# A change to a kernel

A Trainium2 kernel in Tile for eight cores. Each change is traced through the code before it is run; then its result is given, and at the end why.

## The inputs

From the reference program:

~~~python
D_MODEL = 1024
BATCH = 1
SEQ = 512
DEPTH = 2
N_MIXERS = 2
CHUNK = 128
GMLP_WIDTH = 2 * D_MODEL
GMLP_GROUPS = 8
GMLP_GROUP_DIM = GMLP_WIDTH // GMLP_GROUPS
FOX_HEAD_DIM = 64
FOX_HEADS = D_MODEL // FOX_HEAD_DIM
FOX_WIDTH = FOX_HEADS * FOX_HEAD_DIM
Q_BLOCK = 128
D_FF = 4 * D_MODEL
N_GMLP = (DEPTH + 1) // 2
N_FOX = DEPTH // 2
RMS_EPS = 1e-6
LN_EPS = 1e-5
kernel_name = "hybrid_gmlp_fox_sqrelu_trunk"
_drawn_inputs = setup_float32
def setup_float32(seed: int = 0) -> dict:
    key = jax.random.key(0)
    ks = jax.random.split(key, 20)
    f32 = jnp.float32
    D, E, G, W, H, Dh = D_MODEL, GMLP_WIDTH, GMLP_GROUPS, FOX_WIDTH, FOX_HEADS, FOX_HEAD_DIM
    nrm = lambda k, shape, s: jax.random.normal(k, shape, f32) * s
    x = nrm(ks[0], (BATCH, SEQ, D), 1.0)
    gmlp_w_in = nrm(ks[1], (N_GMLP, D, 2 * E), D ** -0.5)
    gmlp_ln_g = 1.0 + nrm(ks[2], (N_GMLP, E), 0.02)
    gmlp_ln_b = nrm(ks[3], (N_GMLP, E), 0.02)
    gmlp_w_s = nrm(ks[4], (N_GMLP, G, CHUNK, CHUNK), CHUNK ** -0.5)
    gmlp_b_s = 1.0 + nrm(ks[5], (N_GMLP, G, CHUNK), 0.1)
    gmlp_w_out = nrm(ks[6], (N_GMLP, E, D), E ** -0.5)
    fox_w_in = nrm(ks[7], (N_FOX, D, 4 * W + H), D ** -0.5)
    fox_b_f = jnp.linspace(0.0, 4.0, H, dtype=f32)[None, :] + nrm(ks[8], (N_FOX, H), 0.1)
    fox_q_g = 1.0 + nrm(ks[9], (N_FOX, Dh), 0.02)
    fox_k_g = 1.0 + nrm(ks[10], (N_FOX, Dh), 0.02)
    fox_w_out = nrm(ks[11], (N_FOX, W, D), W ** -0.5)
    mix_norm_g = 1.0 + nrm(ks[12], (DEPTH, D), 0.02)
    mlp_norm_g = 1.0 + nrm(ks[13], (DEPTH, D), 0.02)
    mlp_w1 = nrm(ks[14], (DEPTH, D, D_FF), D ** -0.5)
    mlp_w2 = nrm(ks[15], (DEPTH, D_FF, D), D_FF ** -0.5)
    return {"x": x, "gmlp_w_in": gmlp_w_in, "gmlp_ln_g": gmlp_ln_g, "gmlp_ln_b": gmlp_ln_b,
            "gmlp_w_s": gmlp_w_s, "gmlp_b_s": gmlp_b_s, "gmlp_w_out": gmlp_w_out,
            "fox_w_in": fox_w_in, "fox_b_f": fox_b_f, "fox_q_g": fox_q_g, "fox_k_g": fox_k_g,
            "fox_w_out": fox_w_out, "mix_norm_g": mix_norm_g, "mlp_norm_g": mlp_norm_g,
            "mlp_w1": mlp_w1, "mlp_w2": mlp_w2}
def setup_float32(seed=0):
    import zlib
    import numpy as np
    out = dict(_drawn_inputs(seed))
    spreads = {}
    factors = {'gmlp_ln_g': 6.803,
     'gmlp_ln_b': 7.147,
     'fox_q_g': 8.0,
     'fox_k_g': 8.0,
     'mix_norm_g': 3.215}
    for name, (base, spread) in spreads.items():
        noise = np.random.default_rng([zlib.crc32(name.encode()), seed]).standard_normal(out[name].shape)
        drawn = base * np.exp(spread * noise) if base else spread * noise
        out[name] = __import__('jax').numpy.asarray(drawn.astype(out[name].dtype))
    for name, factor in factors.items():
        out[name] = (out[name] * factor).astype(out[name].dtype)
    return out
def setup_inputs():
    return {k: jnp.asarray(v).astype(jnp.bfloat16) for k, v in setup_float32(0).items()}
~~~

## The kernel

This version passes the check below.

~~~python
from concourse import bass, mybir
BF = mybir.dt.bfloat16
F32 = mybir.dt.float32
ALU = mybir.AluOpType
ACTF = mybir.ActivationFunctionType
AX = mybir.AxisListType
GROUPS = [list(range(8))]
NCH = 4
I32 = mybir.dt.int32
ALL8 = ("core_a", "core_b", "hbm")
def input_shard_spec():
    return {
        "gmlp_ln_g": (None, ALL8),
        "gmlp_ln_b": (None, ALL8),
        "gmlp_w_s": (None, ALL8, None, None),
        "gmlp_b_s": (None, ALL8, None),
        "gmlp_w_out": (None, ALL8, None),
        "fox_b_f": (None, ALL8),
        "fox_w_out": (None, ALL8, None),
        "mlp_w1": (None, None, ALL8),
        "mlp_w2": (None, ALL8, None),
    }
ORDER = (
    "A.0.0 A.1.0 Aq.0.0 Ax.1.0 Aq.1.0 Ax.0.0 Aq.3.0 B.0.0 A.2.0 A.3.0 Lg.0.0 Ax.3.0 C1.0.0 Ax.2.0 B.1.0 "
    "L1a.0.0 CSP.0.0 Aq.2.0 C1.1.0 B.3.0 L1b.0.0 CST.0.0 C1b.0.0 C1b.1.0 B.2.0 L2a.0.0 C2.0.0 L2b.0.0 "
    "C2.1.0 C3.0.0 C3.1.0 C1.2.0 C1b.2.0 C1.3.0 C4.0.2 C2.2.0 C1b.3.0 C4.1.2 C2.3.0 C3.2.0 C3.3.0 R0.0.0 "
    "C4.2.2 R0.1.1 C4.3.0 R0.2.1 LFa.0.0 TB.0.0 S0.0.1 M1.0.0 LFb.0.0 S0.1.1 M1.1.0 M1.2.0 M2.0.2 LFo.0.0 "
    "R0.3.1 FWa.0.0 S0.2.1 M2.2.2 R1.0.3 FWb.0.2 M2.1.0 S0.3.1 S1.0.2 R1.2.3 M1.3.0 L3a.0.0 F1.0.0 "
    "F1a.0.0 F1b.0.0 Fb.0.0 Fv.0.0 Fq.0.0 S1.2.0 M2.3.2 R1.1.3 F1.2.0 F1a.2.0 Fc1.0.0 Fc2.0.0 F1b.2.0 "
    "Fb.2.0 Fv.2.0 Fc3.0.0 Fc1.2.0 Fq.2.0 R1.3.0 S1.1.1 F2.0.0 Fc2.2.0 F2.2.0 S1.3.2 Fd1.0.0 W3a.0.0 "
    "F1.1.0 Fd2.0.0 F1a.1.0 Fd3.0.0 F1b.1.0 L3b.0.0 Fb.1.0 Fd4.0.0 Fc1.1.0 Fc2.1.0 Fv.1.0 Fc3.2.0 Fc3.1.0 "
    "Fq.1.0 Fd1.1.0 Fd2.1.0 F1.3.0 F1a.3.0 Fd1.2.0 L4a.0.0 Fd3.1.0 F1b.3.0 Fd4.1.0 Fb.3.0 Fd2.2.0 Fv.3.0 "
    "Fd3.2.0 W3b.0.1 Fq.3.0 Fe.0.0 Fc1.3.0 F2.1.0 Fd4.2.0 Fc2.3.0 F31.0.0 Fc3.3.0 Fe.1.0 F30.0.0 F30.1.0 "
    "F31.1.0 Fe.2.0 Fd1.3.0 L4b.0.0 F4.0.0 Fd2.3.0 Fd3.3.0 F4.1.2 Fr1.1.0 Fr0.1.0 Fr1.0.0 Fr0.0.0 Fd4.3.0 "
    "F30.2.0 F5.1.0 F5.0.0 F31.2.0 F6.1.1 Fe.3.0 F2.3.0 F6.0.0 F7.1.1 F4.2.2 Fr0.2.0 Fr1.2.0 F7.0.1 "
    "F30.3.0 F31.3.0 F5.2.0 R2.1.1 F6.2.1 F4.3.2 Fr0.3.0 R2.0.3 Nr.1.0 F7.2.1 Fr1.3.1 S2.1.0 F5.3.0 "
    "N1.1.0 S2.0.2 F6.3.1 R2.2.3 N1.0.0 Nr.0.0 F7.3.3 Nq.1.0 N2.1.2 S2.2.2 Nq.0.0 R2.3.3 N1.2.0 N2.0.3 "
    "Nq.2.0 R3.1.1 S2.3.2 N1.3.0 N2.2.2 Nq.3.0 Nr.3.0 OUT.1.0 N2b.3.0 Nr.2.0 N2a.3.1 R3.0.1 R3.2.0 "
    "R3a.3.0 R3b.3.1 OUT.0.0 OUT.2.0 OUTb.3.0 OUTa.3.0 "
)
def kernel(tc, ins, outs):
    nc = tc.nc
    V, S, G, PE, SY = nc.vector, nc.scalar, nc.gpsimd, nc.tensor, nc.sync
    out = outs[0]
    with (
        tc.sbuf_pool(name="w", bufs=1) as wp,
        tc.sbuf_pool(name="rx", bufs=1) as rp,
        tc.sbuf_pool(name="act", bufs=2) as ap_,
        tc.psum_pool(name="pa", bufs=4) as pa,
        tc.psum_pool(name="pb", bufs=4) as pb,
        tc.manual_schedule(),
    ):
        uid = [0]
        def one(shape, dt, name):
            return wp.tile(shape, dt, name=name)
        def psa(shape, dt=F32):
            uid[0] += 1
            return pa.tile(shape, dt, name=f"pa{uid[0]}", tag="a")
        def psb(shape, dt=F32):
            uid[0] += 1
            return pb.tile(shape, dt, name=f"pb{uid[0]}", tag="b")
        def tmp(shape, dt, tag, bufs=2):
            uid[0] += 1
            return ap_.tile(shape, dt, name=f"{tag}{uid[0]}", tag=tag, bufs=bufs)
        mm = PE.matmul
        SYNC = mybir.DependencyInfo(mybir.DependencyClass.Sync, mybir.DependencyReason.DATA)
        xt = [one([128, 1024], BF, f"xt{c}") for c in range(NCH)]
        rows = one([128, 128], BF, "rows")
        warm = one([128, 2], F32, "warm")
        onesm = one([128, 128], BF, "onesm")
        V.memset(warm[:], 0.0)
        V.memset(onesm[:], 1.0 / 1024)
        gin = one([128, 8, 512], BF, "gin")
        gin_src = ins["gmlp_w_in"][0].rearrange("(k p) f -> p k f", p=128)
        SY.dma_start(out=xt[0][:], in_=ins["x"][0, 0:128, :])
        SY.dma_start(out=rows[0:16, :], in_=ins["mix_norm_g"].rearrange("i (k p) -> (i k) p", p=128))
        S.activation(warm[:, 1:2], warm[:, 0:1], ACTF.Gelu_apprx_tanh)
        SY.dma_start(out=xt[1][:], in_=ins["x"][0, 128:256, :])
        sp_pid = SY.partition_id()
        ac_pid = S.partition_id()
        for q, eng, pid in ((1, S, ac_pid), (0, SY, sp_pid)):
            ks = slice(4 * q, 4 * q + 4)
            for j in range(2):
                eng.dma_start(out=gin[:, ks, 256 * j : 256 * j + 256], in_=gin_src[:, ks, bass.ds(pid * 256 + 2048 * j, 256)])
        for c in range(2, NCH):
            SY.dma_start(out=xt[c][:], in_=ins["x"][0, 128 * c : 128 * c + 128, :])
        ws_raw = one([128, 128], BF, "ws_raw")
        SY.dma_start(out=ws_raw[:], in_=ins["gmlp_w_s"][0, 0])
        lng = one([128, 256], BF, "lng")
        lnb = one([128, 256], BF, "lnb")
        SY.dma_start(out=lng[:], in_=ins["gmlp_ln_g"][0].partition_broadcast(128))
        SY.dma_start(out=lnb[:], in_=ins["gmlp_ln_b"][0].partition_broadcast(128))
        SY.dma_start(out=rows[34:35, :], in_=ins["gmlp_b_s"][0])
        SY.dma_start(out=rows[16:32, :], in_=ins["mlp_norm_g"].rearrange("i (k p) -> (i k) p", p=128))
        for h in range(2):
            SY.dma_start(out=rows[32:33, 64 * h : 64 * h + 64], in_=ins["fox_q_g"][0:1, :])
            SY.dma_start(out=rows[33:34, 64 * h : 64 * h + 64], in_=ins["fox_k_g"][0:1, :])
        gout = one([128, 2, 1024], BF, "gout")
        gout_src = ins["gmlp_w_out"][0].rearrange("(k p) f -> p k f", p=128)
        w1 = [one([128, 8, 512], BF, f"w1_{i}") for i in range(2)]
        w2 = [one([128, 4, 1024], BF, f"w2_{i}") for i in range(2)]
        fw = one([128, 8, 514], BF, "fw")
        fout = one([128, 1024], BF, "fout")
        bf_bc = one([128, 2], BF, "bf_bc")
        bf_half = one([128, 2], F32, "bf_half")
        fsrc = ins["fox_w_in"][0].rearrange("(k p) f -> p k f", p=128)
        last = {}
        def act(*args, **kw):
            last["act"] = S.activation(*args, **kw)
            return last["act"]
        def ld(o, i):
            d = SY.dma_start(out=o, in_=i)
            if "act" in last:
                tc.add_manual_dep(d.ins, last["act"].ins.name, SYNC, reason="pace the weight loads")
        def load_gout(c):
            for q in range(2):
                ld(gout[:, q], gout_src[:, q])
        def load_w1(i, h):
            sa = ins["mlp_w1"][i].rearrange("(k p) f -> p k f", p=128)
            for q in (2 * h, 2 * h + 1):
                ld(w1[i][:, 2 * q : 2 * q + 2, :], sa[:, 2 * q : 2 * q + 2, :])
        def load_w2(i, h):
            sb = ins["mlp_w2"][i].rearrange("(k p) f -> p k f", p=128)
            for q in (2 * h, 2 * h + 1):
                ld(w2[i][:, q], sb[:, q])
        def load_fw(h):
            if h == 0:
                ld(fw[:, :, 256:258], fsrc[:, :, bass.ds(sp_pid * 2 + 4096, 2)])
            for k in (4 * h, 4 * h + 2):
                for j in range(4):
                    ld(fw[:, k : k + 2, 128 * j + j // 2 * 2 : 128 * j + j // 2 * 2 + 128], fsrc[:, k : k + 2, bass.ds(sp_pid * 128 + 1024 * j, 128)])
        def load_fo(c):
            ld(bf_bc[:], ins["fox_b_f"][0].partition_broadcast(128))
            ld(fout[:], ins["fox_w_out"][0])
        loads = dict(
            Lg=load_gout,
            L1a=lambda c: load_w1(0, 0),
            L1b=lambda c: load_w1(0, 1),
            L2a=lambda c: load_w2(0, 0),
            L2b=lambda c: load_w2(0, 1),
            LFa=lambda c: load_fw(0),
            LFb=lambda c: load_fw(1),
            LFo=load_fo,
            L3a=lambda c: load_w1(1, 0),
            L3b=lambda c: load_w1(1, 1),
            L4a=lambda c: load_w2(1, 0),
            L4b=lambda c: load_w2(1, 1),
        )
        ident = one([128, 128], BF, "ident")
        identf = one([128, 128], F32, "identf")
        trif = one([128, 128], F32, "trif")
        cmask = one([128, 128], BF, "cmask")
        mhalf = one([128, 8], F32, "mhalf")
        wsm = one([128, 128], BF, "wsm")
        qT = [one([128, 128], BF, f"qT{c}") for c in range(NCH)]
        G.memset(ident[:], 0.0)
        G.affine_select(out=ident[:], in_=ident[:], pattern=[[-1, 128]], compare_op=ALU.not_equal, fill=1.0, base=0, channel_multiplier=1)
        V.memset(trif[:], 2.0)
        V.memset(cmask[:], 0.0)
        V.memset(mhalf[:], -0.5)
        V.tensor_copy(identf[:], ident[:])
        G.affine_select(out=trif[:], in_=trif[:], pattern=[[1, 128]], compare_op=ALU.is_ge, fill=0.0, base=0, channel_multiplier=-1)
        G.affine_select(out=cmask[:], in_=cmask[:], pattern=[[-1, 128]], compare_op=ALU.is_ge, fill=-1e30, base=0, channel_multiplier=1)
        dv_pid = V.partition_id()
        def keep_warm(n):
            spin = psa([128, 128])
            for _ in range(n):
                PE.matmul(spin[:], onesm[:], onesm[:], start=True, stop=True)
        keep_warm(24)
        cols = one([128, 40], F32, "cols")
        gmix0 = cols[:, 0:8]
        gmix1 = cols[:, 8:16]
        gmlp0 = cols[:, 16:24]
        gmlp1 = cols[:, 24:32]
        qg, kg, bs = cols[:, 32:33], cols[:, 33:34], cols[:, 34:35]
        def bc(ap2, shape):
            return ap2.unsqueeze(2).to_broadcast(shape)
        def bcm(ap2, shape):
            return ap2.unsqueeze(1).to_broadcast(shape)
        rs = {}
        ag = {}
        for s in range(4):
            for c in range(NCH):
                if (s, c) != (3, NCH - 1):
                    rs[s, c] = rp.tile([128, 8, 128], BF, name=f"rs{s}_{c}")
                    ag[s, c] = rp.tile([128, 1024], BF, name=f"ag{s}_{c}")
        rsh = [rp.tile([128, 8, 64], BF, name=f"rsh{q}") for q in range(2)]
        agh = [rp.tile([128, 8, 64], BF, name=f"agh{q}") for q in range(2)]
        st = [rp.tile([128, 8, 6], F32, name=f"st{c}") for c in range(NCH)]
        mr = {(s, c): rp.tile([128, 128], F32, name=f"mr{s}_{c}") for s in (1, 2) for c in range(NCH)}
        souts = [t[:] for t in (*rs.values(), *ag.values(), *st, *mr.values(), *rsh, *agh)]
        nsem = 34 + 3 * NCH
        xo = [one([128, 8, 16], F32, f"xo{c}") for c in range(NCH)]
        z = [one([128, 512], BF, f"z{c}") for c in range(NCH)]
        vt = [one([128, 128], BF, f"vt{c}") for c in range(NCH)]
        kT = one([128, 512], BF, "kT")
        cbn = one([128, 2, 512], F32, "cbn")
        wsT = one([128, 128], BF, "wsT")
        with tc.collective(replica_groups=GROUPS, shared_outs=souts, sems=nsem) as cc:
            sems = iter(cc.sems)
            def bcast(dst, src, pat, kind):
                sem = next(sems)
                inc = cc.remote_dma_broadcast_einops(dst, src, remote_sem=sem, **{kind: pat})
                cc.wait_inc(sem, inc, acquire=[dst])
            live = {}
            def cp(eng, o, i, scale=None):
                if eng == "a":
                    act(o, i, ACTF.Copy, **({} if scale is None else {"scale": scale}))
                elif scale is None:
                    V.tensor_copy(o, i)
                else:
                    V.tensor_scalar(o, i, scale, None, ALU.mult)
            PAIR = ("av", "va", "aa", "vv")
            def A(c, v):
                if c == 0:
                    ct = psa([128, 16], BF)
                    PE.transpose(ct[:], rows[0:16, :], ident[0:16, 0:16])
                    V.tensor_copy(cols[:, 0:16], ct[:])
                xps = psa([128, 4, 128], BF), psb([128, 4, 128], BF)
                for k in range(8):
                    PE.transpose(xps[k // 4][:, k % 4, :], xt[c][:, 128 * k : 128 * k + 128], ident[:])
                hT = tmp([128, 8, 128], BF, "hT", 3)
                V.tensor_tensor(hT[:, 0:4], xps[0][:], bc(gmix0[:, 0:4], [128, 4, 128]), ALU.mult)
                act(hT[:, 4:8], xps[1][:], ACTF.Copy)
                live["hT", c] = hT, xps
                if c == 0:
                    keep_warm(12)
                    for k in range(4, 8):
                        V.tensor_scalar(gin[:, k], gin[:, k], gmix0[:, k : k + 1], None, ALU.mult)
            def Aq(c, v):
                sq = tmp([128, 8, 128], BF, "snd2", 2)
                rstd = tmp([128, 1], F32, "rstdx", 4)
                act(sq[:].rearrange("p a b -> p (a b)"), xt[c][:], ACTF.Square, scale=1.0 / 32, accum_out=rstd[:])
                V.tensor_scalar(rstd[:], rstd[:], 1e-6, None, ALU.add)
                G.tensor_tensor(rstd[:], rstd[:], mhalf[:, 0:1], ALU.pow)
                live["rstd", c] = rstd
            def Ax(c, v):
                for q in range(2):
                    V.tensor_copy(xo[c][:, 4 * q : 4 * q + 4], live["hT", c][1][q][:, :, bass.ds(dv_pid * 16, 16)])
            def B(c, v):
                hT, rstd = live["hT", c][0], live["rstd", c]
                uv = psa([128, 512])
                for k in (4, 5, 6, 7, 0, 1, 2, 3):
                    mm(uv[:], hT[:, k, :], gin[:, k, :], start=(k == 4), stop=(k == 3))
                act(z[c][:], uv[:], ACTF.Gelu_apprx_tanh, scale=rstd[:])
                bst = tmp([128, 6], F32, "bst", 4)
                V.bn_stats(bst[:], z[c][:, 256:512])
                bcast(st[c][:], bst[:], "R p f -> S p R f", "repeat")
            def CSP(c, v):
                G.affine_select(out=wsm[:], in_=ws_raw[:], pattern=[[-1, 128]], compare_op=ALU.is_ge, fill=0.0, base=0, channel_multiplier=1)
            def CST(c, v):
                ct3 = psa([128, 36], BF)
                PE.transpose(ct3[:, 0:35], rows[0:35, :], ident[0:35, 0:35])
                V.tensor_copy(cols[:, 16:35], ct3[:, 16:35])
                V.tensor_scalar(qg, qg, 0.125, None, ALU.mult)
                wps = psa([128, 128], BF)
                PE.transpose(wps[:], wsm[:], ident[:])
                V.tensor_copy(wsT[:], wps[:])
            def evac_a2a(s, c, pA, pB, v):
                snd = tmp([128, 8, 8, 16], BF, "snd", 3)
                sv = snd[:].rearrange("p s d t -> p d s t")
                cp(PAIR[v][0], sv[:, 0:4], pA[:].rearrange("p d (s t) -> p d s t", s=8))
                cp(PAIR[v][1], sv[:, 4:8], pB[:].rearrange("p d (s t) -> p d s t", s=8))
                bcast(rs[s, c][:], snd[:].rearrange("p s d t -> p s (d t)"), "R p S f -> S p R f", "rearrange")
            def reduce_rs(s, c, v):
                if v:
                    t1 = tmp([128, 4, 128], BF, "t1", 1)
                    V.tensor_tensor(t1[:], rs[s, c][:, 0:4], rs[s, c][:, 4:8], ALU.add)
                    t2 = tmp([128, 2, 128], BF, "t2", 1)
                    V.tensor_tensor(t2[:], t1[:, 0:2], t1[:, 2:4], ALU.add)
                    y = tmp([128, 8, 16], F32, "yv")
                    V.tensor_tensor(y[:].rearrange("p d t -> p (d t)"), t2[:, 0], t2[:, 1], ALU.add)
                    return y[:]
                yp = psa([128, 128])
                for r in range(8):
                    mm(yp[:], ident[:], rs[s, c][:, r, :], start=(r == 0), stop=(r == 7))
                return yp[:].rearrange("p (d t) -> p d t", d=8)
            def send_x(s, c, a, b, op=ALU.add):
                h = tmp([128, 16, 8], BF, "h", 4)
                V.tensor_tensor(h[:].rearrange("p t d -> p d t"), a, b, op)
                bcast(ag[s, c][:].rearrange("p (r f) -> p r f", r=8), h[:].rearrange("p t d -> p (t d)"), "R p f -> S p R f", "repeat")
                return h
            def send_ms(s, c, h, v):
                m = tmp([128, 16], F32, "msend", 4)
                if v == 2:
                    ss = psa([128, 16, 8])
                    mm(ss[:], onesm[:], h[:], start=True, stop=True)
                    V.tensor_reduce(m[:], ss[:], AX.X, ALU.add)
                else:
                    ss = psa([128, 16])
                    for k in range(8):
                        mm(ss[:], onesm[:], h[:, :, k], start=(k == 0), stop=(k == 7))
                    cp("av"[v], m[:], ss[:])
                bcast(mr[s, c][:].rearrange("p (r t) -> p r t", r=8), m[:], "R p f -> S p R f", "repeat")
            def mean_sq(dst, s, c):
                mm(dst, mr[s, c][0:1, :], identf[0:1, 0:1], start=True, stop=True)
            def rhs(s, c, k):
                return ag[s, c][:].rearrange("p (n d) -> p d n", d=8)[:, k]
            def C1(c, v):
                mv = tmp([128, 2], F32, "mv", 4)
                V.bn_aggr(mv[:], st[c][:].rearrange("p r f -> p (r f)"))
                rv = tmp([128, 1], F32, "rv", 4)
                V.tensor_scalar(rv[:], mv[:, 1:2], 1e-5, None, ALU.add)
                G.tensor_tensor(rv[:], rv[:], mhalf[:, 0:1], ALU.pow)
                live["mv", c] = mv, rv
            def C1b(c, v):
                v1 = tmp([128, 256], F32, "v1", 2)
                V.scalar_tensor_tensor(v1[:], z[c][:, 256:512], live["mv", c][0][:, 0:1], lng[:], ALU.subtract, ALU.mult)
                live["v1", c] = v1
            def C2(c, v):
                v1, rv = live["v1", c], live["mv", c][1]
                vn = tmp([128, 256], BF, "vn", 3)
                V.scalar_tensor_tensor(vn[:], v1[:], rv[:], lnb[:], ALU.mult, ALU.add)
                sp = psa([128, 256])
                mm(sp[:], wsT[:], vn[:], start=True, stop=True)
                live["sp", c] = sp
            def C3(c, v):
                o = tmp([128, 256], BF, "o")
                V.scalar_tensor_tensor(o[:], live["sp", c][:], bs, z[c][:, 0:256], ALU.add, ALU.mult)
                ops = psa([128, 2, 128], BF)
                for j in range(2):
                    PE.transpose(ops[:, j, :], o[:, 128 * j : 128 * j + 128], ident[:])
                oT = tmp([128, 2, 128], BF, "oT", 3)
                cp("av"[v], oT[:], ops[:])
                live["oT", c] = oT
            def C4(c, v):
                oT = live["oT", c]
                pp = [psb([128, 4, 128]) for _ in range(2)]
                for d in range(8):
                    for k in range(2):
                        mm(pp[d // 4][:, d % 4, :], gout[:, k, 128 * d : 128 * d + 128], oT[:, k, :], start=(k == 0), stop=(k == 1))
                evac_a2a(0, c, *pp, v)
            def R0(c, v):
                y = reduce_rs(0, c, v)
                V.tensor_tensor(xo[c][:], xo[c][:], y, ALU.add)
                send_x(0, c, xo[c][:], bc(gmlp0, [128, 8, 16]), ALU.mult)
                sq = tmp([128, 8, 16], BF, "sqo", 4)
                act(sq[:], xo[c][:], ACTF.Square)
                live["sq", c] = sq
            def S0(c, v):
                r2 = tmp([128, 16], F32, "r2", 4)
                if v:
                    ss = psa([128, 8, 16])
                    mm(ss[:], onesm[:], live["sq", c][:], start=True, stop=True)
                    V.tensor_reduce(r2[:], ss[:].rearrange("p d t -> p t d"), AX.X, ALU.add)
                    V.tensor_scalar(r2[:], r2[:], 1e-6, None, ALU.add)
                else:
                    ss = psa([128, 16])
                    for k in range(8):
                        mm(ss[:], onesm[:], live["sq", c][:, k, :], start=(k == 0), stop=(k == 7))
                    V.tensor_scalar(r2[:], ss[:], 1e-6, None, ALU.add)
                V.reciprocal(r2[:], r2[:])
                live["r2", c] = r2
            def fold(w, g, q, v):
                for j, eng in enumerate(("vvva", "vvaa", "aaaa", "vvvv")[v]):
                    k = 4 * q + j
                    cp(eng, w[:, k], w[:, k], g[:, k : k + 1])
            def FWb(c, v):
                fold(fw, gmix1, 1, v)
                V.tensor_scalar(bf_half[:], bf_bc[:], 0.5, None, ALU.mult)
            def m1(s, i, c):
                hp = psa([128, 4, 128])
                for f in range(4):
                    for k in range(8):
                        mm(hp[:, f, :], w1[i][:, k, 128 * f : 128 * f + 128], rhs(s, c, k), start=(k == 0), stop=(k == 7))
                r = tmp([128, 8, 64], BF, "relu", 2)
                act(r[:].rearrange("p a b -> p (a b)"), hp[:].rearrange("p a b -> p (a b)"), ACTF.Relu)
                a = tmp([128, 4, 128], BF, "sqr", 3)
                rv = r[:].rearrange("p a b -> p (a b)")
                V.tensor_tensor(a[:].rearrange("p a b -> p (a b)"), rv, rv, ALU.mult)
                live["a", s, c] = a
            def M1(c, v):
                m1(0, 0, c)
            def N1(c, v):
                m1(2, 1, c)
            def M2(c, v):
                a = live["a", 0, c]
                pp = [psb([128, 4, 128]) for _ in range(2)]
                for d in range(8):
                    for k in range(4):
                        mm(pp[d // 4][:, d % 4, :], w2[0][:, k, 128 * d : 128 * d + 128], a[:, k, :], start=(k == 0), stop=(k == 3))
                evac_a2a(1, c, *pp, v)
            def R1(c, v):
                y = reduce_rs(1, c, v // 2)
                y2 = tmp([128, 8, 16], F32, "y2", 3)
                V.tensor_tensor(y2[:], y, bcm(live["r2", c][:], [128, 8, 16]), ALU.mult)
                h = send_x(1, c, y2[:], xo[c][:])
                square(c, h, v % 2)
                V.tensor_tensor(xo[c][:], xo[c][:], y2[:], ALU.add)
            def square(c, h, v):
                sq = tmp([128, 16, 8], BF, "sqh", 4)
                if v:
                    V.tensor_tensor(sq[:], h[:], h[:], ALU.mult)
                else:
                    act(sq[:], h[:], ACTF.Square)
                live["sqh", c] = sq
            def S1(c, v):
                send_ms(1, c, live["sqh", c], v)
            def S2(c, v):
                send_ms(2, c, live["sqh", c], v)
            def F1(c, v):
                pq = psa([128, 258])
                for k in range(8):
                    mm(pq[:], rhs(1, c, k), fw[:, k, 0:258], start=(k == 0), stop=(k == 7))
                mc = psa([128, 1])
                mean_sq(mc[:], 1, c)
                pv = psa([128, 256])
                for k in range(8):
                    mm(pv[:], rhs(1, c, k), fw[:, k, 258:514], start=(k == 0), stop=(k == 7))
                live["pj", c] = pq, pv, mc
            def F1a(c, v):
                mc = live["pj", c][2]
                rh = tmp([128, 1], F32, "rh", 4)
                V.tensor_scalar(rh[:], mc[:], 4.0, 4e-6, ALU.mult, ALU.add)
                eq = tmp([128, 1], F32, "eq", 4)
                V.tensor_scalar(eq[:], mc[:], 1e-6, 1e-12, ALU.mult, ALU.add)
                G.tensor_tensor(rh[:], rh[:], mhalf[:, 0:1], ALU.pow)
                live["rh", c] = rh, eq
            def F1b(c, v):
                pq = live["pj", c][0]
                rq = tmp([128, 4], F32, "rq", 4)
                for j in range(4):
                    sq = tmp([128, 64], F32, "sqq", 2)
                    act(sq[:], pq[:, 64 * j : 64 * j + 64], ACTF.Square, scale=0.125, accum_out=rq[:, j : j + 1])
                V.tensor_scalar(rq[:], rq[:], live["rh", c][1][:], None, ALU.add)
                G.tensor_tensor(rq[:], rq[:], mhalf[:, 0:4], ALU.pow)
                live["rq", c] = rq
            def Fb(c, v):
                u = tmp([128, 2], F32, "u", 4)
                V.scalar_tensor_tensor(u[:], live["pj", c][0][:, 256:258], live["rh", c][0][:], bf_half[:], ALU.mult, ALU.add)
                e = tmp([128, 2], F32, "e", 4)
                V.scalar_tensor_tensor(e[:], u[:], -1.0, u[:], ALU.mult, ALU.min)
                act(e[:], e[:], ACTF.Exp, scale=2.0)
                live["u", c] = u, e
            def Fq(c, v):
                qn = tmp([128, 4, 64], F32, "qn", 2)
                V.tensor_tensor(qn[:], live["pj", c][0][:, 0:256].rearrange("p (j f) -> p j f", j=4), bc(live["rq", c][:], [128, 4, 64]), ALU.mult)
                live["qn", c] = qn
            def Fv(c, v):
                pv, rh = live["pj", c][1], live["rh", c][0][:]
                cp("av"[v], vt[c][:], pv[:, 0:128], rh)
                sg = tmp([128, 128], F32, "sg", 4)
                act(sg[:], pv[:, 128:256], ACTF.Tanh, scale=rh)
                live["sg", c] = sg
            def Fc1(c, v):
                e = live["u", c][1]
                nu = tmp([128, 2], F32, "nu", 4)
                V.scalar_tensor_tensor(nu[:], e[:], 6.0, e[:], ALU.add, ALU.mult)
                de = tmp([128, 2], F32, "de", 4)
                V.tensor_scalar(de[:], e[:], 8.0, 12.0, ALU.mult, ALU.add)
                live["nu", c] = nu, de
            def Fc2(c, v):
                de = live["nu", c][1]
                V.reciprocal(de[:], de[:])
            def Fc3(c, v):
                nu, de = live["nu", c]
                V.tensor_tensor(nu[:], nu[:], de[:], ALU.mult)
                E = tmp([128, 2], F32, "E", 4)
                act(E[:], nu[:], ACTF.Exp, scale=2.0)
                live["E", c] = E
            def Fd1(c, v):
                e, E = live["u", c][1], live["E", c]
                num = tmp([128, 2], F32, "num", 4)
                V.scalar_tensor_tensor(num[:], e[:], 1.0, E[:], ALU.add, ALU.subtract)
                den = tmp([128, 2], F32, "den", 4)
                V.scalar_tensor_tensor(den[:], e[:], 1.0, E[:], ALU.add, ALU.add)
                live["num", c] = num, den
            def Fd2(c, v):
                den = live["num", c][1]
                V.reciprocal(den[:], den[:])
                y0, u = live["nu", c][0], live["u", c][0]
                V.scalar_tensor_tensor(y0[:], u[:], 0.0, y0[:], ALU.min, ALU.subtract)
            def Fd3(c, v):
                num, den = live["num", c]
                V.tensor_tensor(num[:], num[:], den[:], ALU.mult)
            def Fd4(c, v):
                nl = tmp([128, 2], F32, "nl", 4)
                V.tensor_tensor(nl[:], live["num", c][0][:], live["nu", c][0][:], ALU.subtract)
                live["nl", c] = nl
            def F2(c, v):
                qn = live["qn", c]
                qkT = [psa([128, 128]) for _ in range(2)]
                for j in range(2):
                    PE.transpose(qkT[j][:], qn[:, 2 * j : 2 * j + 2, :].rearrange("p a b -> p (a b)"), identf[:])
                cp("va"[v], qT[c][:], qkT[0][:], qg)
                cp("av"[v], kT[:, 128 * c : 128 * c + 128], qkT[1][:], kg)
            def Fe(c, v):
                nl = live["nl", c]
                cb = psa([128, 2, 128])
                for h in range(2):
                    mm(cb[:, h, :], nl[:, h : h + 1].to_broadcast([128, 128]), trif[:], start=True, stop=True)
                dst = cbn[:, :, 128 * c : 128 * c + 128]
                if c == 0:
                    V.tensor_copy(dst, cb[:])
                else:
                    V.tensor_tensor(dst, cb[:], cbn[:, :, 128 * c - 1 : 128 * c].to_broadcast([128, 2, 128]), ALU.add)
            def F3(h, c):
                n = 128 * (c + 1)
                sc = psa([128, 512])
                hs = slice(64 * h, 64 * h + 64)
                mm(sc[:, 0:n], qT[c][hs, :], kT[hs, 0:n], start=True, stop=False)
                mm(sc[:, n - 128 : n], ident[:], cmask[:], start=False, stop=True)
                L = tmp([128, 512], F32, "L", 2)
                nm = tmp([128, 1], F32, "nm", 4)
                V.tensor_tensor_reduce(L[:, 0:n], sc[:, 0:n], cbn[:, h, 0:n], -1.0, 3e38, ALU.add, ALU.min, nm[:])
                P = tmp([128, 512], BF, "P", 4)
                rsum = tmp([128, 1], F32, "rsum", 8)
                act(P[:, 0:n], L[:, 0:n], ACTF.Exp, scale=-1.0, bias=nm[:], accum_out=rsum[:])
                live["P", h, c] = P, rsum
            def Fr(h, c, v):
                rsum = live["P", h, c][1]
                V.reciprocal(rsum[:], rsum[:])
                hs = slice(64 * h, 64 * h + 64)
                if ("sgr", c) not in live:
                    live["sgr", c] = tmp([128, 128], F32, "sgr", 4)
                if v:
                    V.tensor_scalar(live["sgr", c][:, hs], live["sg", c][:, hs], rsum[:], rsum[:], ALU.mult, ALU.add)
                else:
                    act(live["sgr", c][:, hs], live["sg", c][:, hs], ACTF.Identity, scale=rsum[:], bias=rsum[:])
            def F4(c, v):
                pts = []
                for h in range(2):
                    pt = psa([128, 4, 128], BF)
                    P = live["P", h, c][0]
                    for j in range(c + 1):
                        PE.transpose(pt[:, j, :], P[:, 128 * j : 128 * j + 128], ident[:])
                    PT = tmp([128, 4, 128], BF, "PT", 4)
                    cp(PAIR[v][h], PT[:, 0 : c + 1, :], pt[:, 0 : c + 1, :])
                    pts.append(PT)
                live["PT", c] = pts
            def F5(c, v):
                ot = psa([128, 128])
                og = tmp([128, 128], BF, "og", 3)
                for h in range(2):
                    hs = slice(64 * h, 64 * h + 64)
                    for j in range(c + 1):
                        mm(ot[:, hs], live["PT", c][h][:, j, :], vt[j][:, hs], start=(j == 0), stop=(j == c))
                V.tensor_tensor(og[:], ot[:], live["sgr", c][:], ALU.mult)
                live["og", c] = og
            def F6(c, v):
                ogp = psa([128, 128], BF)
                PE.transpose(ogp[:], live["og", c][:], ident[:])
                ogT = tmp([128, 128], BF, "ogT", 3)
                cp("av"[v], ogT[:], ogp[:])
                live["ogT", c] = ogT
            def F7(c, v):
                pp = [psb([128, 4, 128]) for _ in range(2)]
                for d in range(8):
                    mm(pp[d // 4][:, d % 4, :], fout[:, 128 * d : 128 * d + 128], live["ogT", c][:], start=True, stop=True)
                evac_a2a(2, c, *pp, v)
            def R2(c, v):
                y = reduce_rs(2, c, v // 2)
                square(c, send_x(2, c, y, xo[c][:]), v % 2)
            def Nq(c, v):
                mc = psa([128, 1])
                mean_sq(mc[:], 2, c)
                r2 = tmp([128, 1], F32, "r2n", 4)
                V.tensor_scalar(r2[:], mc[:], 1e-6, None, ALU.add)
                V.reciprocal(r2[:], r2[:])
                live["r2n", c] = r2
            def Nr(c, v):
                src = ag[2, c][:].rearrange("p (n d) -> p d n", d=8)
                if c < NCH - 1:
                    res = tmp([128, 128], BF, "res", 3)
                    V.tensor_copy(res[:].unsqueeze(1), src[:, bass.ds(dv_pid, 1)])
                    live["res", c] = res
                else:
                    sel = tmp([128, 64], BF, "sel", 1)
                    V.tensor_copy(sel[:], ident[:, bass.ds((dv_pid % 2) * 64, 64)])
                    live["sel"] = sel
                    for q in range(2):
                        res = tmp([128, 128], BF, f"resh{q}", 1)
                        V.tensor_copy(res[:].unsqueeze(1), src[:, bass.ds(dv_pid // 2 + 4 * q, 1)])
                        live["resh", q] = res
            def N2(c, v):
                a, r2 = live["a", 2, c], live["r2n", c]
                snd = tmp([128, 8, 128], BF, "snd2", 2)
                pp = [psb([128, 4, 128]) for _ in range(2)]
                for q in range(2):
                    for k in range(4):
                        mm(pp[q][:], a[:, k, :], w2[1][:, k, 512 * q : 512 * q + 512], start=(k == 0), stop=(k == 3))
                for q in range(2):
                    cp(PAIR[v][q], snd[:, 4 * q : 4 * q + 4], pp[q][:], r2[:])
                bcast(rs[3, c][:], snd[:], "R p S f -> S p R f", "rearrange")
            def R3(c, v):
                yp = psa([128, 128])
                mm(yp[:], live["res", c][:], ident[:], start=True, stop=False)
                for r in range(8):
                    mm(yp[:], ident[:], rs[3, c][:, r, :], start=False, stop=(r == 7))
                h = tmp([128, 128], BF, "hlast", 2)
                cp("av"[v], h[:], yp[:])
                bcast(ag[3, c][:].rearrange("p (r f) -> p r f", r=8), h[:], "R p f -> S p R f", "repeat")
            def N2h(q, c, v):
                a, r2 = live["a", 2, c], live["r2n", c]
                snd = tmp([128, 8, 64], BF, "relu", 2)
                pp = [psb([128, 4, 64]) for _ in range(2)]
                for b in range(2):
                    for k in range(4):
                        d0 = 512 * q + 256 * b
                        mm(pp[b][:], a[:, k, :], w2[1][:, k, d0 : d0 + 256], start=(k == 0), stop=(k == 3))
                for b in range(2):
                    cp(PAIR[v][b], snd[:, 4 * b : 4 * b + 4], pp[b][:], r2[:])
                bcast(rsh[q][:], snd[:], "R p S f -> S p R f", "rearrange")
            def R3h(q, c, v):
                yp = psa([128, 64])
                mm(yp[:], live["resh", q][:], live["sel"][:], start=True, stop=False)
                for r in range(8):
                    mm(yp[:], ident[:], rsh[q][:, r, :], start=False, stop=(r == 7))
                h = tmp([128, 64], BF, "hlasth", 2)
                cp("av"[v], h[:], yp[:])
                bcast(agh[q][:], h[:], "R p f -> S p R f", "repeat")
            def OUT(c, v):
                SY.dma_start(out=out[0, 128 * c : 128 * c + 128, :], in_=ag[3, c][:])
            def OUTh(q, c):
                SY.dma_start(out=out[0, 128 * c : 128 * c + 128, 512 * q : 512 * q + 512], in_=agh[q][:].rearrange("p r f -> p (r f)"))
            stages = dict(A=A, Aq=Aq, B=B, C1=C1, C2=C2, C3=C3, C4=C4, R0=R0, S0=S0, M1=M1, M2=M2, R1=R1)
            stages.update(F1=F1, F1a=F1a, F1b=F1b, S1=S1, S2=S2, Fb=Fb, Fq=Fq, Fv=Fv, Fc1=Fc1, Fc2=Fc2, Fc3=Fc3, Fd1=Fd1, Fd2=Fd2, Fd3=Fd3, Fd4=Fd4, CSP=CSP, Ax=Ax, C1b=C1b, Nr=Nr, CST=CST, F2=F2, Fe=Fe,  F4=F4, F5=F5, F6=F6, F7=F7)
            stages.update(R2=R2, Nq=Nq, N1=N1, N2=N2, R3=R3, OUT=OUT, FWb=FWb)
            stages["F30"] = lambda c, v: F3(0, c)
            stages["F31"] = lambda c, v: F3(1, c)
            stages["Fr0"] = lambda c, v: Fr(0, c, v)
            stages["Fr1"] = lambda c, v: Fr(1, c, v)
            stages["N2a"] = lambda c, v: N2h(0, c, v)
            stages["N2b"] = lambda c, v: N2h(1, c, v)
            stages["R3a"] = lambda c, v: R3h(0, c, v)
            stages["R3b"] = lambda c, v: R3h(1, c, v)
            stages["OUTa"] = lambda c, v: OUTh(0, c)
            stages["OUTb"] = lambda c, v: OUTh(1, c)
            stages["FWa"] = lambda c, v: fold(fw, gmix1, 0, v)
            stages["W3a"] = lambda c, v: fold(w1[1], gmlp1, 0, v)
            stages["W3b"] = lambda c, v: fold(w1[1], gmlp1, 1, v)
            stages["TB"] = lambda c, v: act(warm[:, 1:2], warm[:, 0:1], ACTF.Exp)
            stages.update({k: (lambda f: lambda c, v: f(c))(f) for k, f in loads.items()})
            items = ORDER.split()
            last_b = max(i for i, t in enumerate(items) if t[:2] == "B.")
            for i, item in enumerate(items):
                name, c, v = item.split(".")
                stages[name](int(c), int(v))
                if i == last_b:
                    keep_warm(12)
~~~

## The check

Each version is built for the chip and then run in the instruction-level simulator with its race detector on. The run must end, and the outputs must be finite and agree with the reference within bounds. A version can fail by a data race, a semaphore race, a deadlock, NaN or inf, wrong values, a read of memory that it has not written, or a refusal by the build. The simulator fills memory that was never written with NaN and refuses most reads of bytes that still belong to an earlier tile. Tile gives a tile its slot at its first write; tiles of one tag take their slots in the order in which the code first writes them, while other ready work may be reordered; a deadlock over slots is found when the kernel is built. The race detector takes semaphore waits and drains, with what follows from them, as order. Queue order serves between TensorE's matmuls and transposes, except in the row-tile case below; on another engine it does not order a compute instruction's write after an earlier compute instruction's read, whatever the distance. It also counts as data races, when nothing orders them, two engines on one PSUM bank and 32-partition quadrant, reads included; two matmuls from different row tiles of one tiling mode into one bank and quadrant; and two Pool instructions in which different Q7 cores both read or both write the same 16 partitions, the cores being counted from each operand's start partition. A wait on an engine's compute instruction covers its earlier compute instructions. Most reads of SBUF or PSUM bytes last written under another tensor's name are refused, padding included.

## Change 1, to the kernel above

~~~diff
--- before.py
+++ after.py
@@ -21,22 +21,22 @@
         "mlp_w2": (None, ALL8, None),
     }
 ORDER = (
-    "A.0.0 A.1.0 Aq.0.0 Ax.1.0 Aq.1.0 Ax.0.0 Aq.3.0 B.0.0 A.2.0 A.3.0 Lg.0.0 Ax.3.0 C1.0.0 Ax.2.0 B.1.0 "
-    "L1a.0.0 CSP.0.0 Aq.2.0 C1.1.0 B.3.0 L1b.0.0 CST.0.0 C1b.0.0 C1b.1.0 B.2.0 L2a.0.0 C2.0.0 L2b.0.0 "
-    "C2.1.0 C3.0.0 C3.1.0 C1.2.0 C1b.2.0 C1.3.0 C4.0.2 C2.2.0 C1b.3.0 C4.1.2 C2.3.0 C3.2.0 C3.3.0 R0.0.0 "
-    "C4.2.2 R0.1.1 C4.3.0 R0.2.1 LFa.0.0 TB.0.0 S0.0.1 M1.0.0 LFb.0.0 S0.1.1 M1.1.0 M1.2.0 M2.0.2 LFo.0.0 "
-    "R0.3.1 FWa.0.0 S0.2.1 M2.2.2 R1.0.3 FWb.0.2 M2.1.0 S0.3.1 S1.0.2 R1.2.3 M1.3.0 L3a.0.0 F1.0.0 "
-    "F1a.0.0 F1b.0.0 Fb.0.0 Fv.0.0 Fq.0.0 S1.2.0 M2.3.2 R1.1.3 F1.2.0 F1a.2.0 Fc1.0.0 Fc2.0.0 F1b.2.0 "
-    "Fb.2.0 Fv.2.0 Fc3.0.0 Fc1.2.0 Fq.2.0 R1.3.0 S1.1.1 F2.0.0 Fc2.2.0 F2.2.0 S1.3.2 Fd1.0.0 W3a.0.0 "
-    "F1.1.0 Fd2.0.0 F1a.1.0 Fd3.0.0 F1b.1.0 L3b.0.0 Fb.1.0 Fd4.0.0 Fc1.1.0 Fc2.1.0 Fv.1.0 Fc3.2.0 Fc3.1.0 "
-    "Fq.1.0 Fd1.1.0 Fd2.1.0 F1.3.0 F1a.3.0 Fd1.2.0 L4a.0.0 Fd3.1.0 F1b.3.0 Fd4.1.0 Fb.3.0 Fd2.2.0 Fv.3.0 "
-    "Fd3.2.0 W3b.0.1 Fq.3.0 Fe.0.0 Fc1.3.0 F2.1.0 Fd4.2.0 Fc2.3.0 F31.0.0 Fc3.3.0 Fe.1.0 F30.0.0 F30.1.0 "
-    "F31.1.0 Fe.2.0 Fd1.3.0 L4b.0.0 F4.0.0 Fd2.3.0 Fd3.3.0 F4.1.2 Fr1.1.0 Fr0.1.0 Fr1.0.0 Fr0.0.0 Fd4.3.0 "
-    "F30.2.0 F5.1.0 F5.0.0 F31.2.0 F6.1.1 Fe.3.0 F2.3.0 F6.0.0 F7.1.1 F4.2.2 Fr0.2.0 Fr1.2.0 F7.0.1 "
-    "F30.3.0 F31.3.0 F5.2.0 R2.1.1 F6.2.1 F4.3.2 Fr0.3.0 R2.0.3 Nr.1.0 F7.2.1 Fr1.3.1 S2.1.0 F5.3.0 "
-    "N1.1.0 S2.0.2 F6.3.1 R2.2.3 N1.0.0 Nr.0.0 F7.3.3 Nq.1.0 N2.1.2 S2.2.2 Nq.0.0 R2.3.3 N1.2.0 N2.0.3 "
-    "Nq.2.0 R3.1.1 S2.3.2 N1.3.0 N2.2.2 Nq.3.0 Nr.3.0 OUT.1.0 N2b.3.0 Nr.2.0 N2a.3.1 R3.0.1 R3.2.0 "
-    "R3a.3.0 R3b.3.1 OUT.0.0 OUT.2.0 OUTb.3.0 OUTa.3.0 "
+    "A.0.0 Ax.0.0 Aq.0.0 Aq.1.0 A.1.0 Ax.1.0 Aq.2.0 Aq.3.0 B.0.0 Lg.0.0 A.3.0 A.2.0 C1.0.0 Ax.3.0 B.1.0 "
+    "C1b.0.0 C1.1.0 L1a.0.0 CSP.0.0 B.2.0 C1b.1.0 L1b.0.0 Ax.2.0 C1.2.0 L2a.0.0 C1b.2.0 B.3.0 CST.0.0 "
+    "C2.0.0 L2b.0.0 TB.0.0 C2.2.0 C3.0.0 C3.2.1 C1.3.0 C4.0.2 C2.1.0 C4.2.2 C1b.3.0 C2.3.0 C3.1.0 C3.3.0 "
+    "R0.0.0 C4.1.2 R0.2.1 C4.3.0 LFa.0.0 S0.0.0 R0.1.1 M1.0.0 LFb.0.0 R0.3.1 M1.2.0 M2.0.1 S0.1.1 LFo.0.0 "
+    "S0.2.1 FWa.0.1 S0.3.1 M1.1.0 M2.2.1 R1.0.2 M2.1.2 S1.0.2 FWb.0.0 L3a.0.0 R1.2.3 M1.3.0 F1.0.0 "
+    "F1a.0.0 L3b.0.0 F1b.0.0 Fb.0.0 Fq.0.0 Fv.0.0 S1.2.2 M2.3.2 F1.2.0 R1.1.3 F1a.2.0 F1b.2.0 W3a.0.1 "
+    "Fb.2.0 Fc1.0.0 Fq.2.0 Fv.2.0 R1.3.0 S1.1.1 F2.2.0 W3b.0.0 Fc2.0.0 F2.0.1 Fc3.0.0 Fc1.2.0 S1.3.2 "
+    "F1.1.0 F1a.1.0 Fd1.0.0 Fc2.2.0 F1b.1.0 Fb.1.0 Fd2.0.0 Fd3.0.0 Fc3.2.0 Fv.1.0 Fc1.1.0 Fc2.1.0 Fc3.1.0 "
+    "Fq.1.0 Fd1.2.0 F1.3.0 Fd1.1.0 Fd4.0.0 F1a.3.0 Fd2.1.0 Fd2.2.0 F1b.3.0 Fb.3.0 Fd3.2.0 Fv.3.1 Fc1.3.0 "
+    "Fc2.3.0 Fd3.1.0 Fc3.3.0 Fq.3.0 Fd4.1.0 Fe.0.0 Fd1.3.0 F30.0.0 Fd4.2.0 L4a.0.0 F31.0.0 Fd2.3.0 Fe.1.0 "
+    "F2.1.0 Fr1.0.0 Fd3.3.0 Fe.2.0 F4.0.2 Fr0.0.0 L4b.0.0 F30.1.0 F31.1.0 F5.0.0 F31.2.0 Fd4.3.0 F6.0.1 "
+    "F4.1.1 Fr0.1.0 Fr1.1.0 F30.2.0 Fe.3.0 F2.3.1 F5.1.0 F7.0.1 F4.2.2 Fr0.2.0 Fr1.2.0 F6.1.1 F30.3.0 "
+    "F7.1.1 F31.3.0 F5.2.0 R2.0.1 Fr1.3.0 F6.2.1 F4.3.1 S2.0.0 R2.1.2 Fr0.3.1 F7.2.2 F5.3.0 N1.0.0 F6.3.0 "
+    "R2.2.2 S2.1.2 N1.1.0 F7.3.1 Nq.0.0 Nr.1.0 N2.0.3 S2.2.2 R2.3.3 N1.2.0 Nr.0.0 Nq.1.0 Nr.2.0 N2.1.0 "
+    "R3.0.1 N1.3.0 Nq.2.0 OUT.0.0 S2.3.2 Nr.3.0 R3.1.1 N2.2.1 Nq.3.0 OUT.1.0 N2b.3.1 N2a.3.0 R3.2.1 "
+    "R3b.3.0 R3a.3.0 OUT.2.0 OUTb.3.0 OUTa.3.0 "
 )
 def kernel(tc, ins, outs):
     nc = tc.nc
@@ -304,7 +304,7 @@
                 G.tensor_tensor(rv[:], rv[:], mhalf[:, 0:1], ALU.pow)
                 live["mv", c] = mv, rv
             def C1b(c, v):
-                v1 = tmp([128, 256], F32, "v1", 2)
+                v1 = tmp([128, 256], F32, "v1", 3)
                 V.scalar_tensor_tensor(v1[:], z[c][:, 256:512], live["mv", c][0][:, 0:1], lng[:], ALU.subtract, ALU.mult)
                 live["v1", c] = v1
             def C2(c, v):
~~~

### Trace

1. Hunks in order.
 - ORDER is replaced. The stage bodies stay; their sequence and some variant digits change. It touches the order of first writes in PSUM tags `a` (4 slots) and `b` (4), all `tmp` rings, the loads and the sends.
 - `v1` goes from 2 to 3 buffers: one more [128, 256] F32, 1024 bytes per partition.

2. Are all stages present and producers earlier? Front: Aq.0..3 all precede B.0. C1.c follows B.c, and C1b.2 follows C1.2. CSP precedes CST, which precedes C2.0 (`wsT`), C3.0 (`bs`) and R0.0 (`gmlp0`). R0.c follows C4.c for c = 0,2,1,3; S0.c precedes R1.c, which reads `live["r2", c]`. L1a/L1b precede M1.0, and L2a/L2b precede M2.0. All Gelu calls precede TB's Exp. Closed.

3. Middle and tail. LFa, then FWa; LFb and LFo, then FWb (it reads `bf_bc`); FWb, then F1.0. L3a and L3b precede W3a and W3b, and both precede N1.0. Each chunk has Fc1, Fc2, Fc3, Fd1, Fd2, Fd3, Fd4, Fe in that order: for chunk 3, Fd1.3, Fd2.3, Fd3.3, Fd4.3, Fe.3. F2.1 and Fe.1 precede F30.1; Fe.2 precedes F31.2; Fe.3 and F2.3 precede F30.3, so `kT[hs, 0:n]` and `cbn` are written. F5.3 follows Fr1.3, Fr0.3 and F4.3. L4a/L4b precede N2.0. Nq.c follows S2.c and precedes N2.c. Nr.0, Nr.1, Nr.2 precede their R3; Nr.3 precedes R3b and R3a. No `live` key is missing.

4. Can tag `a` deadlock? Numbering allocations from the first spin: 0 spin; A.0 takes 1 to 3 (`ct`, xps, spin); A.1 is 4, B.0 5, A.3 6, A.2 7, B.1 8, B.2 9, B.3 10, spin 11. Number 10 needs a slot free: Ax.3, the last reader of 6, is earlier. Number 11 needs one more: Ax.2, the last reader of 7, precedes B.3. CST takes 12 and 13; C2.0 14, C2.2 15, C3.0 16, C3.2 17, C2.1 18, C2.3 19. Number 18 needs sp 0, read in C3.0; 19 needs sp 2, read in C3.2. C3.1 and C3.3 are 20 and 21; R0.0 is 22 and needs sp 1, read in C3.1; S0.0 is 23 and needs sp 3, read in C3.3. All are earlier.

5. The long-lived F1 tiles: F1.0 is 32 to 34, S1.2 35, F1.2 36 to 38. These can have the slots of pq, mc, pv of chunk 0, whose readers F1a, F1b, Fb, Fq, Fv.0 all precede. R1.3 is 39; S1.1 is 40 and can have the slot of pq of chunk 2, after F1b.2, Fb.2, Fq.2. F2.2 takes 41 and 42, which can have the slots of mc and pv of chunk 2: F1a.2 and Fv.2 precede. F2.0 takes 43 and 44, S1.3 45, F1.1 46 to 48, F1.3 49 to 51. Number 50 can have the slot of pq 1, and Fq.1 precedes F1.3. Fe.0 is 52 and can have the slot of pv 1 (Fv.1 earlier); F30.0 is 53 and can have that of pq 3 (Fq.3 earlier); Fe.1 is 55 and can have that of pv 3 (Fv.3 earlier). Later `a` tiles are consumed inside their stage. No cycle.

6. Tag `b`: the four A tiles are read by `act` and Ax, all before C4.0. Every later pair is evacuated in its own stage. Closed.

7. The `v1` ring: C1b.0, C1b.1 and C1b.2 precede every C2. With two slots the third first write would wait on C2.0, which comes later. With 3 it fits, and C1b.3 follows C2.0, which frees slot 0. So the second hunk carries the first.

8. Other rings.
 - `hT` (3): the fourth, A.2, needs B.0, earlier.
 - `oT` (3): C3.3 needs C4.0, earlier.
 - `sqr` (3): M1.3 needs M2.0; N1.2 needs M2.3; N1.3 needs N2.0. All earlier.
 - `qn` (2): Fq.1 needs F2.2; Fq.3 needs F2.0. Both earlier.
 - `P` (4): F31.2 is fifth and needs F4.0; F30.3 is seventh and needs F4.1. Earlier.
 - `PT` (4): F4.2 needs F5.0; F4.3 needs F5.1. Earlier.
 - `og` and `ogT` (3): F5.3 needs F6.0; F6.3 needs F7.0. Earlier.
 - `sqh` (4): R2.0 needs S1.0.
 Closed.

9. Does the extra 1024 bytes fit? The Trainium skill gives about 208 KiB usable (224 less 16), 212992 bytes. Tiles pad to 32 bytes per partition.
 - `w`: xt 8192, rows 256, warm 32, onesm 256, gin 8192, ws_raw 256, lng+lnb 1024, gout 4096, w1 16384, w2 16384, fw 8224, fout 2048, bf_* 64, ident 256, identf 512, trif 512, cmask 256, mhalf 32, wsm 256, qT 1024, cols 160, xo 2048, z 4096, vt 1024, kT 1024, cbn 4096, wsT 256: 80960.
 - `rx`: rs and ag 61440, halves 4096, st 768, mr 4096: 70400.
 - `act`: hT 6144, snd2 4096, rstdx and bst 256, snd 6144, t1 1024, t2 512, yv 1024, h 1024, msend 256, mv and rv 256, v1 3072, vn 1536, o 1024, oT 1536, sqo 1024, r2 256, relu 2048, sqr 3072, y2 1536, sqh 1024, thirteen small 4-slot tags (rh, eq, rq, u, e, nu, de, E, num, den, nl, nm, r2n) 1664, sqq 512, qn 2048, sg 2048, L 4096, P 4096, rsum 256, sgr 2048, PT 4096, og 768, ogT 768, res 768, sel 128, resh 512, hlast 512, hlasth 256: 61440.
 Total 212800, only just under. It fits on these figures; a small reserve not printed could use up the margin.

10. New variant digits. S0.0.0 takes the eight-matmul branch: `live["sq", c][:, k, :]` is [128, 16], `ss` [128, 16], the same sum as the reduce branch. F2.x.1 puts qT on ScalarE with `scale=qg` and kT on VectorE with pointer `kg`. Fv.3.1 is a VectorE PSUM read with pointer `rh`. N2.2.1 swaps engines with `r2` as scale. C3.2.1, F4.1.1 and M2.0.1 swap copy engines. Every output is SBUF, each VectorE op has one PSUM tensor input, and GpSimd gets none. Fr0.3.1 computes sg*rsum + rsum, as the Identity form does. All legal and equal in value.

11. Races and semaphores. Each send takes its own semaphore: 4 (B) + 12 (a2a) + 12 (x) + 8 (ms) + 3 + 3 + 2 + 2 = 46 = `34 + 3 * NCH`. Every destination is written once, so no remote write meets an earlier read. The order is common to all cores, and `ld` depends only on an earlier activation. PSUM pools hold whole banks, so two live tiles never share one; within a tile the tile dependencies order two engines, and a tile on a reused slot waits for the earlier tile's last use. Each Pool stage spans partitions from 0, so Q7 core shares do not cross.

12. Weighing: the riskiest change is space, closed by 212800 against about 208 KiB with little slack; next is C1b.2 before C2.0, closed by `tmp([128, 256], F32, "v1", 3)`. No ordering fault stands. The forecast is a pass, with a build refusal for space the main residue.

Verdict before the run: it passes the check (chance of passing: 85 in 100).

### Result

The version passed the check.

## Why change 1 passed

A near version deadlocked:

~~~text
concourse.bass_interp.DeadlockException: Deadlock detected!
Tile v138_440 (needed by I-441, InstTensorScalarPtr from kernel.py::308) is waiting for a slot of tag 'v1' of pool 'act' (bufs=2); all of that tag's slots are held by v130_403, v135_427.
If the tiles on a line above must be live at the same time, raise bufs= for their tag or give some of them another tag.
Core 0, ins I-453, InstBNStats from kernel.py::247 deadlocked waiting for instruction I-441, InstTensorScalarPtr from kernel.py::308 to start in instruction I-453
[cut]
~~~

From that version to this one:

~~~diff
--- before.py
+++ after.py
@@ -305,5 +305,5 @@
                 live["mv", c] = mv, rv
             def C1b(c, v):
-                v1 = tmp([128, 256], F32, "v1", 2)
+                v1 = tmp([128, 256], F32, "v1", 3)
                 V.scalar_tensor_tensor(v1[:], z[c][:, 256:512], live["mv", c][0][:, 0:1], lng[:], ALU.subtract, ALU.mult)
                 live["v1", c] = v1
~~~

The easiest place to break was the `v1` ring. The new `ORDER` runs C1b.0, C1b.1 and C1b.2, then B.3, and only later C2.0. `C2` holds the only read of a `v1` tile, so three tiles are live before the first can be released. The line that keeps this right is `v1 = tmp([128, 256], F32, "v1", 3)`. C1b.3 is the fourth writer, and it comes after C2.0, which frees one slot.

The near version differs only in having 2 there. Its message says v138_440, needed by I-441 (`InstTensorScalarPtr`, the C1b write), waits for a `v1` slot while v130_403 and v135_427 hold both. The `InstBNStats` I-453, B.3's by the order, waits for I-441 to start. The releasing C2.0 read comes behind both in `ORDER`.

The old `ORDER` put C2.0 before C1b.2, which is why two slots were enough there. The deciding rule comes from the check's text, the message and `tc.manual_schedule()`: first writes of one tag go in code order, and where each engine keeps the written order, each needs a slot free by then. The third buffer adds 1024 bytes; by the printed shapes the total is 212800 against the skill's roughly 208 KiB (212992), which the passing build accepts.

On a chip. No chip run of this version is shown, and a pass in the simulator leaves that open.

The trace in hindsight. The forecast was right. Step 7 decided it: C1b.0, C1b.1 and C1b.2 precede every C2, so two slots would block and three do not; the near version's message confirms the first half and the passing run the second. Recounting the tag `a` numbering, the rings, the 46 sends and the space sums agrees with the trace.



Step 9 left open a guess, "a small reserve not printed"; the passing build settles that doubt. Step 12 ranked space above the ring, though both were closed.

To carry over. When stages are reordered, list for each rotating tag the first writes in the new order and check that the reader that frees the slot comes before the write that needs it, then add up any buffer added in bytes.
